# A change to a kernel

A Trainium2 kernel in raw Bass. Each change is traced through the code before it is run; then its result is given, and at the end why.

## The inputs

From the reference program:

~~~python
D_MODEL = 1024
BATCH = 1
SEQ = 256
DEPTH = 2
CHUNK = 64
Q_BLOCK = 128
ROPE_THETA = 500000.0
NORM_EPS = 1e-6
N_MIXERS = 2
DA_HEADS = 8
DA_HEAD_DIM = D_MODEL // (2 * DA_HEADS)
DA_ROT = DA_HEAD_DIM // 4
MLA_HEADS = 16
MLA_Q_RANK = 384
MLA_KV_RANK = 256
MLA_NOPE = 64
MLA_ROPE = 32
MLA_V = 64
FFN_HIDDEN = 2816
CONV_WIDTH = 3
N_DA_LAYERS = (DEPTH + N_MIXERS - 1) // N_MIXERS
N_MLA_LAYERS = DEPTH // N_MIXERS
N_CONV_LAYERS = (DEPTH + N_MIXERS - 1) // N_MIXERS
N_ATTN_LAYERS = DEPTH // N_MIXERS
N_HEADS = 16
N_KV_HEADS = 4
HEAD_DIM = D_MODEL // N_HEADS
GROUP = N_HEADS // N_KV_HEADS
WINDOW = 128
BLOCK = 128
NEG_INF = -1e30
N_BUCKETS = 32
MAX_DISTANCE = 128
PEER_HEADS = 8
N_KEYS = 128
N_EXPERTS = N_KEYS * N_KEYS
PEER_TOPK = 16
QUERY_DIM = 256
SUB_DIM = QUERY_DIM // 2
PEER_CHUNK = 128
RMS_EPS = 1e-6
_drawn_inputs = setup_inputs
def setup_inputs(seed=0):
    out = dict(first_inputs(seed))
    for name, value in second_inputs(seed + 1).items():
        if name != "x":
            out[name + "_2"] = value
    return out
def setup_inputs(seed=0):
    import zlib
    import numpy as np
    out = dict(_drawn_inputs(seed))
    spreads = {}
    factors = {'attn_norm_g': 2.85,
     'ffn_norm_g': 4.421,
     'da_subln_g': 4.836,
     'mla_q_norm_g': 8.0,
     'mla_kv_norm_g': 8.0,
     'ffn_conv_b': 4.578,
     'final_norm_g': 4.127,
     'attn_norm_g_2': 8.0,
     'attn_sink_2': 8.0,
     'rel_bias_2': 8.0,
     'ffn_norm_g_2': 8.0,
     'peer_w_q_2': 3.814,
     'peer_subkeys_2': 3.816,
     'peer_u_2': 4.225,
     'peer_v_2': 3.794,
     'final_norm_g_2': 2.879}
    for name, (base, spread) in spreads.items():
        noise = np.random.default_rng([zlib.crc32(name.encode()), seed]).standard_normal(out[name].shape)
        drawn = base * np.exp(spread * noise) if base else spread * noise
        out[name] = __import__('jax').numpy.asarray(drawn.astype(out[name].dtype))
    for name, factor in factors.items():
        out[name] = (out[name] * factor).astype(out[name].dtype)
    return out
~~~

## The kernel

This version passes the check below. Parts that the changes do not touch are left out, as marked.

~~~python
from contextlib import ExitStack
import numpy as np
import concourse.bass as bass
from concourse import mybir
ALU = mybir.AluOpType
ACT = mybir.ActivationFunctionType
AX = mybir.AxisListType
F32 = mybir.dt.float32
F32R = mybir.dt.float32r
U32 = mybir.dt.uint32
P = 128
T = 256
# ... lines 13 to 80 left out
LEAD = 34
# ... lines 82 to 85 left out
def program(nc, I, consts, hot, laid_columns, laid_rows, out):
    plan = {}
    at = [0, 0]
    def linear(name, blocks, groups):
        plan[name] = (at[0], at[1])
# ... lines 91 to 97 left out
    linear("mla_in", 6, 2)
# ... lines 99 to 109 left out
    linear("gqa_qkv", 12, 3)
# ... lines 111 to 119 left out
    for b in range(2):
        sizes[plan["mla_in"][0] + 4 + b] = 4 * 160
# ... lines 122 to 129 left out
    def v_block(layer, i):
        B = plan[f"peer{layer}"][0] + LEAD
        if i < LEAD - 1:
            return B + i
        return B + 2 * i - LEAD + 2 - (1 if i == P - 1 else 0)
    with ExitStack() as ctx:
# ... lines 136 to 157 left out
        Ah = sb("Ah", [P, 2, T], F32R)
        Al = sb("Al", [P, 2, T], F32R)
# ... lines 160 to 164 left out
        gl = sb("gl", [P, 2, T])
        kept = sb("kept", [P, KEPT - IN_X - 16, T])
        Af = kept[:, 0:2, :]
# ... lines 168 to 191 left out
        def lead_row(layer, j):
# ... lines 193 to 199 left out
            return gl[:, j % 2, :]
        sems = {}
        def S(name):
            if name not in sems:
                sems[name] = ctx.enter_context(nc.semaphore(name))
            return sems[name]
        raw_in = [S(f"raw_in{i}") for i in range(RING)]
        hi_made, lo_made, split_used = S("hi_made"), S("lo_made"), S("split_used")
# ... lines 208 to 252 left out
        da.S, da.PT = view(12288, 16, 384), view(18432, 4, 384)
# ... lines 254 to 270 left out
        mla.S, mla.PT = view(17728, 16, 384), view(23872, 8, 384)
# ... lines 272 to 289 left out
        gqa.S, gqa.PT = view(7168, 16, 512), view(23552, 4, 512)
# ... lines 291 to 330 left out
        G = view(0, P, T)
# ... lines 332 to 338 left out
        for name, kcs in (("n0", 8), ("oda", 8), ("n1", 8), ("n2", 8), ("mcq", 3), ("mck", 2), ("omla", 8), ("n3", 8),
# ... lines 340 to 343 left out
        for i, (name, adds, j) in enumerate((("n0", 0, 0), ("n1", 4, 0), ("n2", 8, 1), ("n3", 12, 1), ("f0", 16, 2), ("n4", 20, 2),
                                             ("n5", 24, 3), ("n6", 28, 4), ("n7", 32, 4), ("f1", 36, 5))):
            norms[name] = (i, adds, j)
        halves = {name: 2 * n for n, name in enumerate(("n1", "n2", "n3", "n5", "n6", "n7", "f1"))}
        BEHIND = ("n0", "n2", "n6")
# ... lines 349 to 351 left out
        tcopies = {"da_qkv": 0, "mla_in": 6, "mla_uq": 8, "mla_ukv": 11, "gqa_qkv": 15}
# ... lines 353 to 360 left out
        def _(pe):
# ... lines 362 to 400 left out
            def rows_group(B, G0, per, ncol, k0=0, ex=0, behind=None):
                pair = 2 * (G0 % 2)
                kc, last = k0, k0 + sum(per) - 1
                for b, m in enumerate(per):
# ... lines 405 to 413 left out
                    i.then_inc(split_used, 1)
# ... lines 415 to 417 left out
            def cols_group(B, G0, ex=0):
                pair = 2 * (G0 % 2)
                for b in range(4):
# ... lines 421 to 427 left out
                    i.then_inc(split_used, 1)
                fresh[0] = None
            def paired_group(B, G0, ex=0):
                pair = 2 * (G0 % 2)
                for b in range(4):
# ... lines 433 to 440 left out
                    i.then_inc(split_used, 1)
                fresh[0] = None
            def wide(name, ah, al, kcs, within={}):
# ... lines 444 to 463 left out
                for kc in range(kcs - 2):
# ... lines 465 to 469 left out
                    i.then_inc(split_used, 1)
                if name in ("down0", "down1"):
                    pe.wait_ge(S("act_lo"), 11 * (int(name[-1]) + 1))
                for t in range(TT):
                    for h in range(2):
                        for kc in (kcs - 2, kcs - 1):
# ... lines 476 to 479 left out
                            if t and h:
                                i.then_inc(split_used, 1)
# ... lines 482 to 520 left out
            def attention(a, groups):
# ... lines 522 to 571 left out
                    for t in range(TT):
                        i = pe.matmul(PS[:, b, t * T:(t + 1) * T], anti,
                                      gqkv[:, t, (GQA_H + GQA_KV) * GQA_DH:(GQA_H + 2 * GQA_KV) * GQA_DH], start=True, stop=True)
                    i.then_inc(aux_full, 1)
                def pairs(s):
                    for j in new_pairs(a, s) if s < a.nsub else ():
                        pair(j)
                def step(s, paired=False):
                    if not paired:
                        pairs(s)
                    if s < a.nsub:
                        scores(s)
                    if 0 <= s - 5 < a.nsub:
                        turn_weights(s - 5)
                    if s == 7:
                        for g in groups:
                            acc_ready(g)
                        if a is gqa:
                            pe.wait_ge(S("v_turned"), 1)
                        if a is da:
                            pe.wait_ge(S("copied_act"), 6)
                            pe.wait_ge(S("copied_dve"), 6)
                    if s >= 7:
                        values(s - 7)
                    elif paired:
                        pairs(s + 1)
                    if a is not da and s >= a.nsub + 5:
                        turn_heads(a, (0,) if s == a.nsub + 5 else (1, 2), bank)
                def rest(first, paired=False):
                    for s in range(first, a.nsub + 7):
                        step(s, paired and s == first)
                    ao = S(f"{nm}_o_read")
                    acc_free[groups[-1]] = acc_free[groups[-1] - 1] = [(ao, 2 * DA_H if a is da else 4)]
                    bank_free[4] = [(ao, 2 * DA_H if a is da else 5)]
# ... lines 606 to 612 stand in the diff
                    n = u_block(layer, i)
                    pe.wait_ge(lo_made, made(n) + ex)
                    if i >= LEAD + 2:
                        pe.wait_ge(h_summed, h0 + i - 1 + exa)
                    elif layer:
                        pe.wait_ge(h_summed, P - LEAD)
                    s = n % RING
                    both = PS[:, 6 + i % 2, :].rearrange("p (c t) -> p c t", c=2)
                    for k in range(KD):
                        if i == LEAD and k % 2 == 0:
                            pe.wait_ge(S("x_low"), 4 * layer + k // 2 + 1)
                        pe.matmul(both, hi[:, s, k * P:(k + 1) * P], xx[:, :, k, :], start=k == 0, stop=False)
                    for k in range(KD):
                        m = pe.matmul(both[:, 0, :], lo[:, s, k * P:(k + 1) * P], xh[:, k, :], start=False, stop=k == KD - 1)
                    m.then_inc(split_used, 1)
# ... lines 628 to 634 stand in the diff
                            ts = slice(t * P, (t + 1) * P)
                            w = slice(h * 512, (h + 1) * 512)
                            m = mm3(PS[:, 2 * ((G0 + h) % 2) + t, :], Ah[:, i % 2, ts], Al[:, i % 2, ts],
                                    hi[:, s, w], lo[:, s, w], i == 0, i == P - 1)
                            if i == P - 1 and not (t and h):
                                m.then_inc(part_summed, 1)
                    m.then_inc(split_used, 1)
                pe.wait_ge(S("lead_gelu"), LEAD * (layer + 1) - 1)
                for i in range(4):
                    values(i)
                for b in range(4, 8):
                    for s, v in bank_free[b]:
                        pe.wait_ge(s, v)
                with pe.Fori(0, (LEAD - 6) // 4, 1) as it:
                    for i in range(4, 8):
                        values(i, it * 4, it * 4)
                values(LEAD - 2)
                for i in (LEAD, LEAD + 1):
                    hidden(i)
                    values(i - 1)
                with pe.Fori(0, (P - LEAD - 2) // 4, 1) as it:
                    for i in range(LEAD + 2, LEAD + 6):
                        hidden(i, it * 8, it * 4)
                        values(i - 1, it * 8, it * 4)
                values(P - 1)
                for h in range(2):
                    acc_free[G0 + h] = [(x_new, xadds[f"peer{layer}"] + 3 + h)]
            def routing(layer):
                wq = f"wq{layer}"
                B, G0 = plan[wq]
                ra, rd = S("rq_act"), S("rq_dve")
                def scores(j):
                    pe.wait_ge(ra, 4 * layer + j + 1)
                    pe.wait_ge(rd, 4 * layer + j + 1)
# ... lines 669 to 684 left out
                def lead(j):
# ... lines 686 to 703 left out
                    m.then_inc(split_used, 1)
# ... lines 705 to 798 left out
            norm("n2")
            rows_linear("mla_in", [([2] * 4, 512, 0), ([4, 4], 160, 0)])
# ... lines 801 to 824 left out
            for layer in range(2):
                if layer:
                    norm("n6")
                    B, G1 = plan["gqa_qkv"]
                    G0 = plan["gqa_wo"][1]
                    step, rest, pairs, turn_v = attention(gqa, (G0, G0 + 1))
                    for g in range(3):
# ... lines 832 to 834 left out
                        acc_free[G1 + g] = [(s, tcopies["gqa_qkv"] + g + 1) for s in tcopy]
# ... lines 836 to 846 left out
        def _(act):
            cp = nc.scalar
            def split(B, size=BLK, ex=0):
                s = B % RING
                act.wait_ge(raw_in[s], landed[B] + 4 * ex)
                if B >= RING:
                    act.wait_ge(split_used, B - RING + 1 + ex)
                cp.activation(hi[:, s, 0:size], raw[:, s, 0:size], ACT.Copy).then_inc(hi_made, 1)
            nxt = [0]
            def splits_to(B):
                while nxt[0] < B:
                    split(nxt[0], sizes.get(nxt[0], BLK))
                    nxt[0] += 1
            def turned(name, gain, first=0, ks=None):
                base, kcs = xt[name]
                for k in range(kcs) if ks is None else ks:
                    if k % 2 == 0:
                        act.wait_ge(aux_full, aux_at[(name, k // 2)])
                        b = aux_bank[(name, k // 2)]
                    sc = 1.0 if gain is None else (pT[:, gain + k:gain + k + 1] if isinstance(gain, int) else gain)
                    cp.activation(xh[:, first + k, :], PS[:, b, (k % 2) * T:(k % 2 + 1) * T], ACT.Copy,
                                  scale=sc).then_inc(xt_hi, 1)
            def norm(name, gain=None):
                i, adds, j = norms[name]
                def scale(t):
                    act.wait_ge(S("rstd_made"), 2 * i + t + 1)
                    cp.activation(XS[:, t, 512:D], X[:, t, 512:D], ACT.Copy, scale=rstd[:, t:t + 1]).then_inc(xs_made, 1)
                def root(t):
                    act.wait_ge(S("half_summed"), halves[name] + t + 1)
                    act.wait_ge(sq_made, 4 * i + 2 * t + 2)
                    cp.activation(ss[:, 6 + t:7 + t], ss[:, 2 * t + 1:2 * t + 2], ACT.Sqrt, bias=eps_half[:, t:t + 1]).then_inc(rt_made, 1)
                whole = name not in ("f0", "f1") + BEHIND
                if not adds:
                    act.wait_ge(S("set_up"), 1)
                cp.activation(small[:, 58:59], ss[:, 4:5], ACT.Sqrt)
                for q, (t, w) in enumerate(quarters):
                    if adds:
                        act.wait_ge(x_new, adds - 3 + q)
                    elif q % 2 == 0:
                        act.wait_ge(S(f"x_in{t}"), 16)
                    cp.activation(XS[:, t, w], X[:, t, w], ACT.Square, scale=0.5 * D ** -0.5,
                                  accum_out=ss[:, q:q + 1]).then_inc(sq_made, 1)
                    if q == (2 if name in ("n6", "f1") else 1):
                        root(0)
                    if q == 2 and whole:
# ... lines 892 to 897 stand in the diff
                if whole:
                    scale(1)
                if gain is not None:
                    turned(name, gain)
            def two_norms(gain):
                i = norms["f0"][0]
                def root_both(t):
                    act.wait_ge(ms_made, 2 * i + 2 * t + 2)
                    cp.activation(rt2[:, t:t + 1], ms2[:, t:t + 1], ACT.Sqrt).then_inc(rt_made, 1)
                def scale(t):
                    act.wait_ge(S("rstd_made"), 2 * i + t + 1)
                    cp.activation(XS[:, t, 512:D], XS[:, t, 512:D], ACT.Copy, scale=rs2[:, t:t + 1]).then_inc(xs_made, 1)
                cp.activation(small[:, 58:59], ss[:, 4:5], ACT.Sqrt)
                for q, (t, w) in enumerate(quarters):
                    act.wait_ge(x_new, norms["f0"][1] - 3 + q)
                    cp.activation(junk[:, t, w], X[:, t, w], ACT.Square, scale=0.5 * D ** -0.5,
                                  accum_out=ss[:, q:q + 1]).then_inc(sq_made, 1)
                    act.wait_ge(S("y_made"), q + 1)
                    cp.activation(junk2[:, t, w], XS[:, t, w], ACT.Square, scale=0.5 * D ** -0.5,
                                  accum_out=sy[:, q:q + 1]).then_inc(sq_made, 1)
                    if q == 1:
                        root_both(0)
                scale(0)
                root_both(1)
                scale(1)
                turned("n4", gain)
                for t in range(TT):
                    cp.activation(ss[:, 6 + t:7 + t], ss[:, 4 + t:5 + t], ACT.Sqrt).then_inc(rt_made, 1)
            def rows_copy(name, g, G0, size, dst, bank_ex=0, ex=0):
                cp.copy(dst(0), PS[:, 2 * (G0 % 2), 0:size]).then_inc(S("copied_act"), 1)
            def attention(a):
                nm = a.name
                w_all = P * len(a.blocks)
                def soft(s):
# ... lines 932 to 1002 left out
            def after(B):
                act.wait_ge(split_used, B)
# ... lines 1005 to 1028 left out
            def qkv_copy(g, it=0):
                ex = it * 2
                act.wait_ge(split_used, B + 4 * g + 4 + ex * 4)
# ... lines 1032 to 1060 left out
            def ffn(layer, nm, gain):
# ... lines 1062 to 1065 left out
                def conv_a(g, it=0):
                    act.wait_ge(split_used, B + 4 * g + 4 + it * 8)
# ... lines 1068 to 1104 left out
            norm("n2", G_ATTN + KD)
            def rows_linear(name, groups, dst, after=(), normed=None):
# ... lines 1107 to 1113 left out
                def copy(g):
                    act.wait_ge(split_used, ends[g])
# ... lines 1116 to 1129 left out
            copies = tcopies["mla_in"]
# ... lines 1131 to 1141 left out
            rows_linear("mla_in", [([2] * 4, 512, 0), ([4, 4], 160, 0)],
                        lambda t, g: proj[:, t, 0:512] if g == 0 else proj[:, t, 512:672], {0: q_part}, "n2")
# ... lines 1144 to 1152 left out
            for g in range(4):
                act.wait_ge(split_used, B + g + 1)
# ... lines 1155 to 1163 left out
            for g in range(6):
                if g < 5:
                    splits_to(B + 4 * g + 8)
                if g < 2:
                    act.wait_ge(split_used, B + 4 * g + 4)
# ... lines 1169 to 1182 left out
            def routing(layer):
# ... lines 1184 to 1192 left out
                for g in range(4):
                    if g < 3:
                        splits_to(B + 4 * g + 8)
                    act.wait_ge(split_used, B + 4 * g + 4)
# ... lines 1197 to 1201 left out
                def lead(j):
                    act.wait_ge(split_used, u_block(layer, j) + 1)
# ... lines 1204 to 1218 left out
                def batch(b):
                    act.wait_ge(aux_full, n0 + b + 1)
                    src = PS[:, 4 + (n0 + b) % 4, :].rearrange("p (t i) -> p t i", t=4)
                    dst = G[:, :, 4 * b:4 * b + 4].rearrange("p i t -> p t i")
# ... lines 1223 to 1241 left out
            def peer(layer, lead):
                B, _ = plan[f"peer{layer}"]
                a0 = layer * P
                M = B + LEAD
                h0 = LEAD * layer
                def gelu(i, exa=0):
                    act.wait_ge(S("h_summed"), (P - LEAD) * layer + i - LEAD + 1 + exa)
                    cp.activation(gl[:, i % 2, :], gl[:, i % 2, :], ACT.Gelu).then_inc(S("gelu_made"), 1)
                def lead_high(i, ex=0):
                    act.wait_ge(S("lead_weighed"), h0 + i + 1 + ex)
                    if i >= 2:
                        act.wait_ge(split_used, v_block(layer, i - 2) + 1 + ex)
                    g = G[:, bass.ds(i + ex, 1), :].rearrange("p a b -> p (a b)")
                    cp.activation(Ah[:, i % 2, :], g, ACT.Copy).then_inc(S("lead_high"), 1)
# ... lines 1256 to 1285 left out
            B, G0 = plan["gqa_qkv"]
            def group_copy(g):
                act.wait_ge(split_used, B + 4 * g + 4)
# ... lines 1289 to 1311 left out
        def _(dve):
# ... lines 1313 to 1324 left out
            def split(B, size=BLK, ex=0):
                s = B % RING
                dve.wait_ge(hi_made, made(B) + ex)
                V.tensor_tensor(lo[:, s, 0:size], raw[:, s, 0:size], hi[:, s, 0:size].bitcast(F32),
                                ALU.subtract).then_inc(lo_made, 1)
# ... lines 1330 to 1338 left out
            def exp_small(x, n, ni, r, p):
                link(V.tensor_scalar(x, x, -87.0, 88.0, ALU.max, ALU.min))
                link(V.tensor_scalar(n, x, 1.0 / float(np.log(2.0)), 12582912.0, ALU.mult, ALU.add))
                link(V.tensor_scalar(n, n, 12582912.0, None, ALU.subtract))
# ... lines 1343 to 1356 left out
            def splits_to(B):
                while nxt[0] < B:
                    split(nxt[0], sizes.get(nxt[0], BLK))
                    nxt[0] += 1
            def turned(name, gain, first=0, ks=None):
                base, kcs = xt[name]
                for k in range(kcs) if ks is None else ks:
# ... lines 1364 to 1367 left out
                    if gain is None:
                        i = V.tensor_tensor(xl[:, first + k, :], src, xhk, ALU.subtract)
                    else:
                        g = pT[:, gain + k:gain + k + 1] if isinstance(gain, int) else gain
                        i = V.scalar_tensor_tensor(xl[:, first + k, :], src, g, xhk, ALU.mult, ALU.subtract)
# ... lines 1373 to 1381 left out
                    V.tensor_scalar(ss[:, 4 + t:5 + t], ss[:, 2 * t:2 * t + 1], ss[:, 2 * t + 1:2 * t + 2], EPS / 4, ALU.add,
                                    ALU.add).then_inc(ms_made, 1)
            def half_sum(name, t):
                dve.wait_ge(sq_made, 4 * norms[name][0] + 2 * t + 1)
                V.tensor_scalar(eps_half[:, t:t + 1], ss[:, 2 * t:2 * t + 1], EPS / 4, None, ALU.add).then_inc(S("half_summed"), 1)
            def root(name, t):
                i, adds, j = norms[name]
                dve.wait_ge(ms_made, 2 * i + t + 1)
                dve.wait_ge(rt_made, 2 * i + t + 1)
                rsqrt_one(ss[:, 4 + t:5 + t], ss[:, 6 + t:7 + t], rstd[:, t:t + 1], rstd[:, 2 + t:3 + t]).then_inc(S("rstd_made"), 1)
            def scaled(name, t):
                i, adds, j = norms[name]
                dve.wait_ge(S("rstd_made"), 2 * i + t + 1)
                if name == "f1":
                    dve.wait_ge(S("gain_in"), 32)
                    for w in ((slice(0, 512), slice(512, D)) if t else (slice(0, D),)):
                        V.scalar_tensor_tensor(XS[:, t, w], X[:, t, w], rstd[:, t:t + 1], fing[:, w], ALU.mult,
                                               ALU.mult).then_inc(S("final_made"), 1)
                else:
                    V.tensor_scalar(XS[:, t, 0:512], X[:, t, 0:512], rstd[:, t:t + 1], None, ALU.mult).then_inc(xs_made, 1)
            def add_x(name, B_end, then, gain):
                _, G0 = plan[name]
                if "peer" in name:
                    dve.wait_ge(S("x_back"), 16 * (int(name[-1]) + 1))
                for q, (t, w) in enumerate(quarters):
                    if q < 3:
                        dve.wait_ge(part_summed, 3 * list(xadds).index(name) + q + 1)
                    else:
                        mean(then, 0)
                        if "peer" not in name:
                            root(then, 0)
                        dve.wait_ge(split_used, B_end)
                    V.tensor_tensor(X[:, t, w], X[:, t, w], PS[:, 2 * ((G0 + q % 2) % 2) + t, :], ALU.add).then_inc(x_new, 1)
                    if q % 2:
# ... lines 1416 to 1421 stand in the diff
                    root(then, 1)
                    return
                if "peer" in name:
                    root(then, 0)
                scaled(then, 0)
                mean(then, 1)
                root(then, 1)
                scaled(then, 1)
                if gain is not None:
                    turned(then, gain)
            def two_norms(gain):
                i, adds, _ = norms["f0"]
                _, G0 = plan["down1"]
                def add(q):
                    t, w = quarters[q]
                    if q < 3:
                        dve.wait_ge(part_summed, 3 * list(xadds).index("down1") + q + 1)
                    else:
                        dve.wait_ge(split_used, plan["down1"][0] + FT)
                    V.tensor_tensor(X[:, t, w], X[:, t, w], PS[:, 2 * ((G0 + q % 2) % 2) + t, :], ALU.add).then_inc(x_new, 1)
                    dve.wait_ge(x_new, adds - 3 + q)
                    V.tensor_tensor(XS[:, t, w], X[:, t, w], fing[:, w], ALU.mult).then_inc(S("y_made"), 1)
                def means(t):
                    dve.wait_ge(sq_made, 4 * i + 4 * t + 3)
                    V.tensor_scalar(ss[:, 4 + t:5 + t], ss[:, 2 * t:2 * t + 1], ss[:, 2 * t + 1:2 * t + 2], EPS / 4, ALU.add,
                                    ALU.add).then_inc(ms_made, 1)
                    dve.wait_ge(ms_made, 2 * i + 2 * t + 1)
                    link(V.tensor_scalar(tmp2[:, t:t + 1], ss[:, 4 + t:5 + t], EPS, sy[:, 2 * t:2 * t + 1], ALU.mult, ALU.add))
                    dve.wait_ge(sq_made, 4 * i + 4 * t + 4)
                    V.tensor_tensor(ms2[:, t:t + 1], tmp2[:, t:t + 1], sy[:, 2 * t + 1:2 * t + 2], ALU.add).then_inc(ms_made, 1)
                def root_both(t):
                    dve.wait_ge(rt_made, 2 * i + t + 1)
                    rsqrt_one(ms2[:, t:t + 1], rt2[:, t:t + 1], rs2[:, t:t + 1], tmp2[:, t:t + 1]).then_inc(S("rstd_made"), 1)
                def scale(t):
# ... lines 1456 to 1485 left out
            def rope(x1, x2, cos, sin, t1, t2, o1=None, o2=None):
# ... lines 1487 to 1489 left out
                last([V.tensor_tensor(o1, o1, t2, ALU.subtract), V.tensor_tensor(o2, o2, t1, ALU.add)])
# ... lines 1491 to 1625 left out
            def qkv_copy(g, it=0):
                dve.wait_ge(split_used, B + 4 * g + 4 + it * 8)
# ... lines 1628 to 1636 left out
            def parameters():
# ... lines 1638 to 1645 left out
                link(V.tensor_tensor(neg_lam, lam_sum[:, 1:2], lam_sum[:, 0:1], ALU.subtract))
# ... lines 1647 to 1689 left out
            def ffn(layer):
# ... lines 1691 to 1714 left out
                def lo_out(g, it=0):
                    dve.wait_ge(S("act_hi"), base + g + 1 + it * 2)
                    V.tensor_tensor(actL[:, bass.ds(2 * g + it * 4, 2), :].rearrange("p a b -> p (a b)"), prod[:, g % 2, :],
                                    actH[:, bass.ds(2 * g + it * 4, 2), :].rearrange("p a b -> p (a b)").bitcast(F32),
                                    ALU.subtract).then_inc(S("act_lo"), 1)
# ... lines 1720 to 1746 left out
                wide(f"down{layer}", 22, *(("f0", G_CONV2) if layer else ("n2", G_ATTN + KD)))
            ffn(0)
            def rows_linear(name, groups, dst, after=(), normed=None):
# ... lines 1750 to 1757 left out
                for g in range(len(groups)):
                    if g + 1 < len(groups):
                        one(g + 1)
                    dve.wait_ge(split_used, ends[g])
# ... lines 1762 to 1778 left out
            def q_part():
                dve.wait_ge(S("copied_act"), tcopies["mla_in"] + 1)
                scaled_part(0, 0, MLA_QR)
                splits_to(plan["mla_uq"][0] + 1)
            rows_linear("mla_in", [([2] * 4, 512, 0), ([4, 4], 160, 0)],
                        lambda t, g: proj[:, t, 0:512] if g == 0 else proj[:, t, 512:672], {0: q_part}, "n2")
# ... lines 1785 to 1788 left out
            dve.wait_ge(S("copied_act"), tcopies["mla_in"] + 2)
# ... lines 1790 to 1811 left out
            for g in range(4):
                dve.wait_ge(split_used, B + g + 1)
# ... lines 1814 to 1828 left out
            for g in range(6):
# ... lines 1830 to 1836 left out
                if g in (2, 3):
                    dve.wait_ge(S("mix_read"), 2)
                    dve.wait_ge(split_used, B + 4 * g + 4)
# ... lines 1840 to 1849 left out
                if g >= 4:
                    if g == 5:
                        splits_to(plan["cout"][0] + RING - 1)
                    dve.wait_ge(split_used, B + 4 * g + 4)
# ... lines 1854 to 1860 left out
                    V.tensor_tensor(actL[:, half, :], cvY[:, g - 4], actH[:, half, :].bitcast(F32), ALU.subtract).then_inc(S("mix_lo"), 1)
            wide("cout", 8, "n5", G_FFN2)
            def routing(layer):
# ... lines 1864 to 1881 left out
                for g in range(4):
                    if g < 3:
                        splits_to(B + 4 * g + 8)
                    dve.wait_ge(split_used, B + 4 * g + 4)
# ... lines 1886 to 1904 left out
                V.tensor_tensor(cand2[:, :, :, 0:TOPK], tv, tv[:, :, :, 0:1].to_broadcast([P, TT, PH, TOPK]), ALU.subtract).then_inc(step, 1)
# ... lines 1906 to 1911 left out
                for r, step_p, first in ((ra, TOPK, 0), (rb, CUT, WHOLE * TOPK - WHOLE * CUT)):
                    link(V.tensor_scalar(r, tpf, 1.0 / step_p, -first / step_p - (step_p - 1) / (2.0 * step_p), ALU.mult, ALU.add))
                    link(V.tensor_scalar(r, r, whole, None, ALU.add))
                    link(V.tensor_scalar(r, r, whole, None, ALU.subtract))
# ... lines 1916 to 1919 left out
                V.tensor_tensor(rb, tpf, rows_end[:, 0], ALU.subtract).then_inc(S("places_made"), 1)
# ... lines 1921 to 1958 left out
                              .to_broadcast([P, 5, P]))
                    V.tensor_tensor(first, iota5, chosen, ALU.is_equal).then_inc(hot, 1)
                    for k in range(3):
                        t = 4 * b + k + 4 * ex
                        V.tensor_scalar(oh[:, b % HOTS, 1, (k + 1) * P:(k + 2) * P], iota, selT[:, 0, bass.ds(t, 1)],
                                        selT[:, 2, bass.ds(t, 1)], ALU.is_equal, ALU.mult).then_inc(hot, 1)
                for b in range(HOTS):
                    batch(b)
                with dve.Fori(0, 64 // HOTS - 1, 1) as it:
                    for b in range(HOTS, 2 * HOTS):
                        batch(b, it * HOTS)
            def peer(layer):
                B, _ = plan[f"peer{layer}"]
                M = B + LEAD
                dve.wait_ge(S("dense_read"), 64 * (layer + 1))
                def weigh_lead(i):
                    dve.wait_ge(S("lead_gelu"), LEAD * layer + i + 1)
                    V.tensor_tensor(G[:, i, :], G[:, i, :], lead_row(layer, i), ALU.mult).then_inc(S("lead_weighed"), 1)
                def x_low(n):
                    w = slice(2 * n, 2 * n + 2)
                    V.tensor_tensor(xl[:, w, :], xw[:, w, :], xh[:, w, :].bitcast(F32),
                                    ALU.subtract).then_inc(S("x_low"), 1)
                for i in range(8):
                    weigh_lead(i)
                split(M)
                for p in (1, 2):
                    for i in range(4 * p + 4, 4 * p + 8):
                        weigh_lead(i)
                    split(M + p)
                for p in range(3, LEAD - 13):
                    weigh_lead(p + 13)
                    split(M + p)
                for n in range(4):
                    x_low(n)
# ... lines 1993 to 1999 stand in the diff
                    split(M + p)
                p0 = LEAD + 3
                with dve.Fori(0, (P - LEAD - 2) // 2, 1) as it:
                    for x in range(2):
                        add_parts(LEAD + x, it * 2)
                        split(M + p0 + 2 * x, BLK, it * 4)
                        split(M + p0 + 2 * x + 1, BLK, it * 4)
# ... lines 2007 to 2012 stand in the diff
                add_x(f"peer{layer}", B + 2 * P, *(("f1", None) if layer else ("n6", G_ATTN2)))
            routing(0)
            peer(0)
            clear_keys(gqa)
            B, G0 = plan["gqa_qkv"]
            copies = tcopies["gqa_qkv"]
            rows = S("gqa_rows_ready")
            def group_copy(g):
                dve.wait_ge(split_used, B + 4 * g + 4)
                dve.wait_ge(S("rstd_made"), 2 * norms["n6"][0] + 2)
                V.tensor_scalar(gqkv[:, 1, qkv_cols[g]:qkv_cols[g] + 512], PS[:, 2 * ((G0 + g) % 2) + 1, :], rstd[:, 1:2], None,
                                ALU.mult).then_inc(S("copied_dve"), 1)
            def both_copied(g):
                dve.wait_ge(S("copied_act"), copies + g + 1)
                dve.wait_ge(S("copied_dve"), copies + g + 1)
            one, rest = attention(gqa)
            splits_to(B + 8)
            group_copy(0)
            both_copied(0)
            last([V.tensor_copy(kdup[:, t], gqkv[:, t, D:D + GQA_KV * GQA_DH].rearrange("p (g d) -> p g d", d=GQA_DH)
                                .unsqueeze(2).to_broadcast([P, GQA_KV, 2, GQA_DH])) for t in range(TT)])
            V.tensor_copy(small[:, 5:6], neg_lam).then_inc(rows, 1)
            splits_to(B + 12)
            group_copy(1)
            both_copied(1)
            V.tensor_copy(small[:, 5:6], neg_lam).then_inc(rows, 1)
            for s in range(3):
                one(s)
            group_copy(2)
            both_copied(2)
            V.tensor_copy(small[:, 5:6], neg_lam).then_inc(rows, 1)
            rest(3)
            wide("gqa_wo", 8, "n7", G_FFN2 + KD)
            routing(1)
            peer(1)
        @block.gpsimd
        def _(pool):
# ... lines 2050 to 2065 left out
            for layer in range(2):
                if layer:
                    attention(gqa)
                a0 = layer * P
                pool.wait_ge(split_used, plan[f"wq{layer}"][0] + 16)
                for n in range(4):
                    w = slice(2 * n, 2 * n + 2)
                    nc.gpsimd.tensor_tensor(xw[:, w, :], xl[:, w, :].bitcast(F32), xh[:, w, :].bitcast(F32),
                                            ALU.add).then_inc(S("x_whole"), 1)
                pool.wait_ge(S("places_made"), layer + 1)
                st = seltmp[1]
                for m in range(DVE_KEYS, TOPK):
                    nc.gpsimd.tensor_scalar(st[:, :, :, m], tijf[:, 1].rearrange("p t h k -> p (t h) k"), float(m), None,
                                            ALU.is_equal).then_inc(S("keys_compared"), 1)
                pool.wait_ge(S("keys_compared"), (TOPK - DVE_KEYS) * (layer + 1))
                keys = sif.rearrange("p t (h c) k -> p (t h) c k", c=2)[:, :, 1, DVE_KEYS:]
                nc.gpsimd.tensor_tensor(st[:, :, :, DVE_KEYS:], st[:, :, :, DVE_KEYS:],
                                        keys.unsqueeze(2).to_broadcast([P, TT * PH, TOPK, TOPK - DVE_KEYS]),
                                        ALU.mult).then_inc(S("keys_picked"), 1)
                def lead_low(i, ex=0):
                    pool.wait_ge(S("lead_high"), LEAD * layer + i + 1 + ex)
                    if i >= 2:
                        pool.wait_ge(split_used, v_block(layer, i - 2) + 1 + ex)
                    g = G[:, bass.ds(i + ex, 1), :].rearrange("p a b -> p (a b)")
                    nc.gpsimd.tensor_tensor(Al[:, i % 2, :], g, Ah[:, i % 2, :].bitcast(F32), ALU.subtract).then_inc(S("a_made"), 1)
                def weigh(i, ex=0):
                    pool.wait_ge(S("gelu_made"), (P - LEAD) * layer + i - LEAD + 1 + ex)
                    pool.wait_ge(split_used, v_block(layer, i - 2) + 1 + 2 * ex)
                    s = i % 2
                    g = G[:, bass.ds(i + ex, 1), :].rearrange("p a b -> p (a b)")
                    nc.gpsimd.tensor_tensor(Af[:, s, :], gl[:, s, :], g, ALU.mult).then_inc(S("a_raw"), 1)
                    nc.gpsimd.tensor_tensor(Ah[:, s, :], gl[:, s, :], g, ALU.mult).then_inc(S("a_raw"), 1)
                    pool.wait_ge(S("a_raw"), 2 * ((P - LEAD) * layer + i - LEAD) + 2 + 2 * ex)
                    nc.gpsimd.tensor_tensor(Al[:, s, :], Af[:, s, :], Ah[:, s, :].bitcast(F32), ALU.subtract).then_inc(S("a_made"), 1)
                lead_low(0)
                lead_low(1)
                with pool.Fori(0, (LEAD - 2) // 2, 1) as it:
                    for i in (2, 3):
                        lead_low(i, it * 2)
                weigh(LEAD)
# ... lines 2106 to 2112 stand in the diff
                sp.dma_start(X[:, t, :], I["x"][0][t * P:(t + 1) * P, :]).then_inc(S(f"x_in{t}"), 16)
                if t == 0:
                    sp.dma_start(con[:, 0:P], consts[:, 0:P]).then_inc(S("ident_in"), 16)
            sp.dma_start(pT[:, 0:KD], laid_columns[:, 0:KD]).then_inc(S("first_gain_in"), 16)
            def load(dst, src):
                sp.dma_start(dst, src).then_inc(params_in, 16)
            def parameters():
                sp.dma_start(pT[:, KD:], laid_columns[:, KD:]).then_inc(S("columns_in"), 16)
                load(con[:, P:], consts[:, P:])
                load(lamv, laid_rows[:, 0:4 * DA_DH].rearrange("o (k d) -> o k d", d=DA_DH).to_broadcast([P, 4, DA_DH]))
                load(sinks, laid_rows[:, 4 * DA_DH:].to_broadcast([P, GQA_H]))
                load(subg, I["da_subln_g"].rearrange("l (p o) -> p (l o)", o=1))
                load(hotv[0:BUCKETS + 1, :], hot[:, 0:512])
                load(relv[0:BUCKETS, :], I["rel_bias_2"])
                load(relv[BUCKETS:BUCKETS + 1, :], hot[BUCKETS:BUCKETS + 1, 512:])
            def block_in(B, src, ex=0, shape=None):
                s = B % RING
                if B >= RING:
                    if B - RING in leads:
                        sp.wait_ge(split_used, B - RING + 1)
                    else:
                        sp.wait_ge(lo_made, made(B - RING) + ex)
                n = 1
                for d in src.shape[1:]:
                    n *= d
                dst = raw[:, s, 0:n]
                if len(src.shape) == 3:
                    dst = dst.rearrange("p (a b) -> p a b", a=src.shape[1])
                elif len(src.shape) == 4:
                    dst = dst.rearrange("p (a b c) -> p a b c", a=src.shape[1], b=src.shape[2])
                sp.dma_start(dst, src).then_inc(raw_in[s], 16)
            def tiles(w):
                return w.rearrange("(k p) n -> p k n", p=P)
            def wide(name, w, kcs):
# ... lines 2147 to 2149 left out
            def ffn(layer):
# ... lines 2151 to 2153 left out
                def group(it):
                    for b in range(4):
                        s = (B + b) % RING
                        sp.wait_ge(lo_made, made(B + b - RING) + it * 4)
# ... lines 2158 to 2160 left out
                        sp.dma_start(dst, src).then_inc(raw_in[s], 16)
                with sp.Fori(0, 11, 1) as it:
# ... lines 2163 to 2177 left out
            B = plan["mla_in"][0]
# ... lines 2179 to 2193 left out
            sp.wait_ge(split_used, plan["up1"][0] + 44)
            sp.dma_start(fing, I["final_norm_g"].unsqueeze(0).to_broadcast([P, D])).then_inc(S("gain_in"), 16)
            even("cin", I["conv_w_in_2"][0], 6, (2, 3, 4, 5, 0, 1))
            wide("cout", I["conv_w_out_2"][0], KD)
            def peer(layer):
                B = plan[f"peer{layer}"][0]
                u, v = I["peer_u_2"][layer], I["peer_v_2"][layer]
                def u_in(i, ex=0, exb=0):
                    block_in(u_block(layer, i), u[bass.ds(i * P + ex * P, P), :], exb)
                def v_in(i, ex=0, exb=0):
                    block_in(v_block(layer, i), v[bass.ds(i * P + ex * P, P), :], exb)
                for i in range(LEAD):
                    u_in(i)
                    if i == 0:
                        sp.wait_ge(xs_made, 4 * norms["n7" if layer else "n5"][2] + 4)
                        sp.dma_start(aside, X[:, :, :]).then_inc(S("x_aside"), 16)
                for i in range(4):
                    v_in(i)
                with sp.Fori(0, (LEAD - 6) // 4, 1) as it:
                    for i in range(4, 8):
                        v_in(i, it * 4, it * 4)
                v_in(LEAD - 2)
                sp.wait_ge(S("lead_weighed"), LEAD * layer + KEPT)
                sp.wait_ge(S("x_aside"), 16 * (layer + 1))
                sp.dma_start(X[:, :, :], aside).then_inc(S("x_back"), 16)
                with sp.Fori(0, (P - LEAD) // 2, 1) as it:
                    for i in (LEAD, LEAD + 1):
                        u_in(i, it * 2, it * 4)
                        v_in(i - 1, it * 2, it * 4)
                v_in(P - 1)
            even("wq0", I["peer_w_q_2"][0], 4)
            peer(0)
            even("gqa_qkv", I["attn_w_qkv_2"][0], 3, (2, 0, 1))
            sp.wait_ge(split_used, plan["gqa_qkv"][0] + 4)
            sp.wait_ge(S("table_out"), 16)
            for n in range(1, 4):
                bias_heads(sp, n)
# ... lines 2231 to 2237 stand in the diff
        "da_subln_g", "da_w_o", "mla_w_in", "mla_q_norm_g", "mla_kv_norm_g", "mla_w_uq", "mla_w_ukv", "mla_w_o",
        "ffn_w_up", "ffn_conv_w", "ffn_conv_b", "ffn_w_down", "final_norm_g", "conv_norm_g_2", "conv_w_in_2",
        "conv_w_2", "conv_w_out_2", "attn_norm_g_2", "attn_w_qkv_2", "attn_sink_2", "attn_w_o_2", "rel_bias_2",
        "ffn_norm_g_2", "peer_w_q_2", "peer_subkeys_2", "peer_u_2", "peer_v_2", "final_norm_g_2"]
_COLUMNS = ["attn_norm_g", "ffn_norm_g", "mla_q_norm_g", "mla_kv_norm_g", "conv_norm_g_2", "attn_norm_g_2", "ffn_norm_g_2",
            "conv_w_2", "ffn_conv_w", "ffn_conv_b"]
_ROWS = ["da_lam_q1", "da_lam_q2", "da_lam_k1", "da_lam_k2", "attn_sink_2"]
def kernel(**inputs):
    import concourse.bacc as bacc
    from concourse.bass_utils import run_bass_kernel_spmd
    nc = bacc.Bacc("TRN2", target_bir_lowering=False, num_devices=1, dynamic_dma_scratch_size=1024)
    arrays, I = {}, {}
    for name in _INS:
        if name in _COLUMNS or name in _ROWS:
            continue
        a = np.asarray(inputs[name])
        if name == "peer_u_2":
            a = a.reshape(2, P, P, KD, P).transpose(0, 1, 4, 3, 2).reshape(2, P * P, D)
        if name == "peer_subkeys_2":
            a = a.reshape(2, 2 * PH, P, P).transpose(0, 3, 1, 2)
        a = np.ascontiguousarray(a)
        arrays["in_" + name] = a
        I[name] = nc.dram_tensor("in_" + name, a.shape, mybir.dt.from_np(a.dtype), kind="ExternalInput").ap()
    columns = [np.asarray(inputs[name]).reshape(-1, P) for name in _COLUMNS[:-2]]
    for l in range(2):
        columns += [np.asarray(inputs[name])[l].reshape(-1, P) for name in _COLUMNS[-2:]]
    rows = [np.asarray(inputs[name]).reshape(1, -1) for name in _ROWS]
    laid = []
    for name, a in (("laid_columns", np.concatenate(columns).T), ("laid_rows", np.concatenate(rows, axis=1))):
        arrays[name] = np.ascontiguousarray(a)
        laid.append(nc.dram_tensor(name, a.shape, F32, kind="ExternalInput").ap())
    packed, hot = shape_constants()
    arrays["shape_constants"], arrays["bucket_rows"] = packed, hot
    c = nc.dram_tensor("shape_constants", packed.shape, F32, kind="ExternalInput").ap()
# ... lines 2272 to 2276 left out
~~~

## The check

Each version is built for the chip and then run in the instruction-level simulator with its race detector on. The run must end, and the outputs must be finite and agree with the reference within bounds. A version can fail by a data race, a semaphore race, a deadlock, NaN or inf, wrong values, a read of memory that it has not written, or a refusal by the build. The simulator fills memory that was never written with NaN and refuses most reads of bytes that still belong to an earlier tile.

## Change 1, to the kernel above

~~~diff
--- before.py
+++ after.py
@@ -606,7 +606,7 @@
                 return step, rest, pairs, turn_v
             def peer(layer):
                 B, G0 = plan[f"peer{layer}"]
-                a0 = layer * P
+                a0 = layer * (P - 1)
                 h_summed, a_made = S("h_summed"), S("a_made")
                 h0 = (P - LEAD) * layer - LEAD
                 def hidden(i, ex=0, exa=0):
@@ -628,7 +628,10 @@
                 def values(i, ex=0, exa=0):
                     n = v_block(layer, i)
                     pe.wait_ge(lo_made, made(n) + ex)
-                    pe.wait_ge(a_made, a0 + i + 1 + exa)
+                    if i < P - 1:
+                        pe.wait_ge(a_made, a0 + i + 1 + exa)
+                    else:
+                        pe.wait_ge(S("a_last"), layer + 1)
                     s = n % RING
                     for t in range(TT):
                         for h in range(2):
@@ -892,6 +895,7 @@
                         scale(0)
                 if name in BEHIND:
                     turned(name, gain)
+                    splits_to(plan["mla_in" if name == "n2" else "gqa_qkv"][0] + 4)
                     root(1)
                     return
                 root(1)
@@ -1416,6 +1420,7 @@
                         half_sum(then, t)
                 if then in BEHIND:
                     turned(then, gain)
+                    splits_to(B_end + 4)
                     mean(then, 1)
                     if "peer" in name:
                         root(then, 0)
@@ -1993,7 +1998,7 @@
                     split(M + LEAD - 13 + n)
                 def add_parts(i, ex=0):
                     dve.wait_ge(split_used, u_block(layer, i) + 1 + 2 * ex)
-                    dve.wait_ge(S("a_made"), P * layer + i - 1 + ex)
+                    dve.wait_ge(S("a_made"), (P - 1) * layer + i - 1 + ex)
                     V.tensor_reduce(gl[:, i % 2, :], PS[:, 6 + i % 2, :].rearrange("p (c t) -> p t c", c=2), AX.X,
                                     ALU.add).then_inc(S("h_summed"), 1)
                 for p in range(LEAD - 9, LEAD + 3):
@@ -2007,6 +2012,15 @@
                 add_parts(P - 2)
                 split(B + 2 * P - 1)
                 add_parts(P - 1)
+                last_row = (P - LEAD) * (layer + 1)
+                s = (P - 1) % 2
+                dve.wait_ge(S("gelu_made"), last_row)
+                dve.wait_ge(split_used, v_block(layer, P - 3) + 1)
+                dve.wait_ge(S("a_raw"), 2 * last_row - 2)
+                V.tensor_tensor(Af[:, s, :], gl[:, s, :], G[:, P - 1, :], ALU.mult).then_inc(S("a_raw"), 1)
+                V.tensor_tensor(Ah[:, s, :], gl[:, s, :], G[:, P - 1, :], ALU.mult).then_inc(S("a_raw"), 1)
+                dve.wait_ge(S("a_raw"), 2 * last_row)
+                V.tensor_tensor(Al[:, s, :], Af[:, s, :], Ah[:, s, :].bitcast(F32), ALU.subtract).then_inc(S("a_last"), 1)
                 nxt[0] = B + 2 * P
                 if layer == 0:
                     splits_to(B + 2 * P + 2)
@@ -2106,7 +2120,6 @@
                 with pool.Fori(0, (P - LEAD - 2) // 2, 1) as it:
                     for i in (LEAD + 1, LEAD + 2):
                         weigh(i, it * 2)
-                weigh(P - 1)
         @block.sync
         def _(sp):
             for t in range(TT):
@@ -2231,7 +2244,7 @@
             wide("gqa_wo", I["attn_w_o_2"][0], KD)
             even("wq1", I["peer_w_q_2"][1], 4)
             peer(1)
-            sp.wait_ge(S("a_made"), 2 * P)
+            sp.wait_ge(S("a_last"), 2)
             sp.dma_start(fing, I["final_norm_g_2"].unsqueeze(0).to_broadcast([P, D])).then_inc(S("gain_in"), 16)
             sp.wait_ge(S("gain_in"), 32)
 _INS = ["x", "attn_norm_g", "ffn_norm_g", "da_w_qkv", "da_lam_q1", "da_lam_k1", "da_lam_q2", "da_lam_k2",
~~~

### Trace

1. The hunks, in order.
 - PE `peer`: `a0 = layer * (P - 1)`, so `a_made` is counted at 127 per layer.
 - PE `values`: row 127 waits on the new semaphore `a_last` at `layer + 1`; other rows keep `a_made`.
 - ACT `norm`: under `if name in BEHIND`, a new `splits_to(plan["mla_in" if name == "n2" else "gqa_qkv"][0] + 4)` sits between `turned` and `root(1)`. It touches raw, hi, `raw_in`, `split_used`, `hi_made`, `nxt`.
 - DVE `add_x`: under `if then in BEHIND`, `splits_to(B_end + 4)`. It touches raw, hi, lo, `hi_made`, `lo_made`.
 - DVE `add_parts`: the `a_made` base becomes `(P - 1) * layer`.
 - DVE `peer` end: three tensor_tensor instructions on Af, Ah, Al slot 1, with waits on `gelu_made`, `split_used`, `a_raw`; they increment `a_raw` and `a_last`.
 - Pool: `weigh(P - 1)` removed.
 - SP: the final wait is `a_last` at 2 in place of `a_made` at 2P.

2. The `a_made` counts. Pool does lead_low for rows 0..33 (34 increments), `weigh(LEAD)`, then (128-34-2)//2 = 46 trips of two rows, 35..126. That is 34 + 1 + 92 = 127 per layer. In layer 1 PE row 0 waits 127 + 1 = 128, and row 126 waits 127 + 127 = 254, the final total. Row 127 waits `a_last` 2. The loop in PE covers `hidden(36..127)` with `values(35..126)`; its traced `i` is 36..39, so `i < P - 1` picks the `a_made` branch, with `exa` reaching 88. `values(P - 1)` is traced alone. The counts agree.

3. `add_parts` in layer 1, i=127: the wait is 127 + 126 = 253, meaning rows 0..125 are made. Slot 127 % 2 = 1 of gl was last read for row 125, so the wait covers that reader. For i = 34 in layer 1 it is 127 + 33 = 160, rows 0..32 of the layer, the same meaning as before. The base shift is consistent.

4. The last row on DVE. `last_row` is 94 in layer 0. Is gl slot 1 ready? `gelu_made` 94 is the gelu of row 127, since ACT signals one per row from 34. Is Ah/Al slot 1 free? `split_used` at `v_block(layer, 125) + 1` means PE has finished row 125. That row's matmuls waited for `a_made` of row 125, so Pool's read of Af slot 1 is finished too. `a_raw` at 2·94 - 2 = 186 is all 93 Pool rows, each incremented twice. DVE then brings it to 188, waits for 188 and subtracts. That wait matters: the Trainium skill warns that a same-engine read after write on VectorE needs a semaphore. It closes.

5. `a_raw` has two writing engines now. In layer 1 Pool's row 34 waits 2·94 + 2 = 190. The base 188 consists of 186 Pool increments and 2 DVE increments. Pool reaches layer 1's row 34 only after `gelu_made` 95, which follows `h_summed` 95 from DVE, issued after DVE waited on `a_raw` 188. The two sources are ordered. Operands are all SBUF and full-partition, and Ah written as F32R is the same form Pool used.

6. DVE `add_x`. `then` is one of n2 (after down0) or n6 (after peer0). For peer0, `B_end` is B + 2P and `nxt` was already brought to B + 2P + 2, so blocks +2 and +3 are new. They wait `hi_made` from ACT. ACT under n6 does `turned` first and then `splits_to(gqa_qkv + 4)`; DVE does `turned` first too. Neither split on ACT waits for something DVE issues later than its own `turned`: `raw_in` comes from SP, whose reload waits `lo_made` of earlier blocks. For n2, ACT targets `mla_in + 4` and DVE targets `down0 + 22 + 4`. With the wide product of 22 blocks just before `mla_in`, these look like one number; the plan lines between are left out. n2 and n6 look sound.

7. BEHIND has a third member: `BEHIND = ("n0", "n2", "n6")`. The ACT expression is `"mla_in" if name == "n2" else "gqa_qkv"`. For n0 the target becomes `gqa_qkv + 4`. Does ACT's `norm` run with n0? The call itself is in left-out lines. Inside `norm`, `if not adds: act.wait_ge(S("set_up"), 1)` and `elif q % 2 == 0: act.wait_ge(S(f"x_in{t}"), 16)` apply only to an entry with `adds` 0, and the table gives that to n0 alone. It also waits `x_in{t}`, the first load of X. So the function serves n0 as the first norm of the kernel. DVE has no counterpart, because `add_x` is never followed by n0.

8. What ACT then does. `nxt` starts at 0, so `splits_to` emits a split for every block from about 0 up to `gqa_qkv + 3`, all ahead of `root(1)` of n0. This range contains the da, ffn, mla, conv and routing weights and all 256 blocks of `peer0`, since `even("wq0")`, `peer(0)`, `even("gqa_qkv")` is the load order. Each split with B >= RING has `act.wait_ge(split_used, B - RING + 1)`. `split_used` is incremented only by PE matmul groups.

9. Can PE advance that far while ACT sits in this list? ACT's queue is strict FIFO by the Trainium skill, so nothing traced after the list can run.
 - `root(1)` of n0 is behind it, so `rt_made` lacks its second increment; DVE's `root("n0", 1)`-style wait (`rt_made` at `2 * i + t + 1` = 2) could not be met.
 - da attention waits `pe.wait_ge(S("copied_act"), 6)`; those increments come from ACT's `qkv_copy`, behind the list.
 - In `peer(0)`, PE's `values` waits `a_made`, Pool's `lead_low` waits `lead_high`, and that is ACT's `lead_high`, also behind the list.
 So `split_used` stops early, at the latest before the da attention's output weights are used.

10. Does RING let the list drain without PE? The last wait asks for `split_used` at least `gqa_qkv + 3 - RING + 1`. To avoid peer0's values, RING would have to exceed about 256 slots. A block is 1024 fp32 elements wide, 4 KiB per partition, in raw alone, against 224 KiB per partition of SBUF. It cannot be that large. The cycle is ACT split → PE `split_used` → ACT copies queued behind the split. It holds on every schedule.

11. Could the build refuse first, at `landed[B]` or `sizes` for a block inside a Fori range? `sizes.get` has a default; how `landed` is filled is left out, so a lookup error cannot be excluded, but splits inside loops already use `landed[B]` with an offset. A race before the stall is not shown: the early splits use the same waits as before, and PE and SP proceed by the same counts.

12. Ranking. The last-row move to DVE, the `a_made` rebasing and the n2/n6 prefetches close. The n0 case of the ACT prefetch does not: ACT is held in splits for far later blocks while PE, DVE and Pool wait for ACT work behind them. The forecast is a hang near the first attention layer.

Verdict before the run: it deadlocks (chance of passing: 4 in 100).

### Result

The version passed the check. It also gave the right result on a Trainium2 chip.

## Why change 1 passed

A near version failed with a semaphore race:

~~~text
SemaphoreRace: DVE (I-13874) increments semaphore 158:a_made from 127 to 128 and is not ordered after PE (I-5830)'s wait for it >= 127, which can be met by Pool (I-15360) (incremented it to 127) and also by this update: on hardware the wait may pass after either.
~~~

From that version to this one:

~~~diff
--- before.py
+++ after.py
@@ -607,5 +607,5 @@
             def peer(layer):
                 B, G0 = plan[f"peer{layer}"]
-                a0 = layer * P
+                a0 = layer * (P - 1)
                 h_summed, a_made = S("h_summed"), S("a_made")
                 h0 = (P - LEAD) * layer - LEAD
@@ -629,5 +629,8 @@
                     n = v_block(layer, i)
                     pe.wait_ge(lo_made, made(n) + ex)
-                    pe.wait_ge(a_made, a0 + i + 1 + exa)
+                    if i < P - 1:
+                        pe.wait_ge(a_made, a0 + i + 1 + exa)
+                    else:
+                        pe.wait_ge(S("a_last"), layer + 1)
                     s = n % RING
                     for t in range(TT):
@@ -1996,5 +1999,5 @@
                 def add_parts(i, ex=0):
                     dve.wait_ge(split_used, u_block(layer, i) + 1 + 2 * ex)
-                    dve.wait_ge(S("a_made"), P * layer + i - 1 + ex)
+                    dve.wait_ge(S("a_made"), (P - 1) * layer + i - 1 + ex)
                     V.tensor_reduce(gl[:, i % 2, :], PS[:, 6 + i % 2, :].rearrange("p (c t) -> p t c", c=2), AX.X,
                                     ALU.add).then_inc(S("h_summed"), 1)
@@ -2018,5 +2021,5 @@
                 V.tensor_tensor(Ah[:, s, :], gl[:, s, :], G[:, P - 1, :], ALU.mult).then_inc(S("a_raw"), 1)
                 dve.wait_ge(S("a_raw"), 2 * last_row)
-                V.tensor_tensor(Al[:, s, :], Af[:, s, :], Ah[:, s, :].bitcast(F32), ALU.subtract).then_inc(S("a_made"), 1)
+                V.tensor_tensor(Al[:, s, :], Af[:, s, :], Ah[:, s, :].bitcast(F32), ALU.subtract).then_inc(S("a_last"), 1)
                 nxt[0] = B + 2 * P
                 if layer == 0:
@@ -2242,5 +2245,5 @@
             even("wq1", I["peer_w_q_2"][1], 4)
             peer(1)
-            sp.wait_ge(S("a_made"), 2 * P)
+            sp.wait_ge(S("a_last"), 2)
             sp.dma_start(fing, I["final_norm_g_2"].unsqueeze(0).to_broadcast([P, D])).then_inc(S("gain_in"), 16)
             sp.wait_ge(S("gain_in"), 32)
~~~

The riskiest place is the handover of row `P - 1` to DVE. Before its subtract, DVE waits on `a_raw` at `2 * last_row - 2` and then `2 * last_row`. Those counts show that Pool finished both products of row 126, not its later subtract, which is what brings `a_made` to 127.

In the near version the DVE subtract also incremented `a_made`. The message says it takes 127 to 128 while PE's wait for 127 "can be met by Pool (I-15360)" or by DVE (I-13874). In layer 0 that wait is row 126's. If DVE counted first, PE could read `Al` slot 0 before Pool wrote it. The rule, one wait met by either of two unordered increments, comes from the message.

Here `.then_inc(S("a_last"), 1)` gives DVE its own semaphore, and PE's row 127 and SP wait on it. `a_made` is then Pool's alone, 34 + 1 + 92 = 127 per layer, which the `P - 1` bases match. `a_raw` still has two writers, but DVE waits for Pool's 186 before adding, and Pool's layer 1 rows follow `gelu_made` 95.

The new prefetch runs only for n2 and n6: ACT's `root` indexes `halves[name]`, which has no n0, and DVE's `add_x` is never followed by n0.

The trace in hindsight. Step 7 went wrong. From `if not adds` and `x_in{t}` it concluded that "the function serves n0", without tracing that call. Every call of ACT's `norm` reaches `root(0)` at `q == 1` or `q == 2`, and `root` evaluates `halves[name] + t + 1`. The printed `halves` holds n1, n2, n3, n5, n6, n7 and f1, so an n0 call would stop with a lookup error even in the passing kernel. The n0 branches are therefore unused in this function, and the `else` arm of the new target means n6.

Steps 8 to 10 build a cycle on that nonexistent call, and step 12 forecasts a hang from it.

Steps 2 to 6 recount correctly: 127 per layer, 186 and 188 for `a_raw`, 190 for Pool's first layer 1 row. They never state why the last subtract, with these waits, needs a semaphore other than `a_made`: `a_raw` 186 does not cover Pool's row 126 subtract.

To carry over. When one row's work moves to another engine, check whether its increment can reach a shared counter before the old engine's previous one. Before tracing a branch for a name, run that name through every table lookup in the function.
